# A change to a kernel

A Trainium2 kernel in raw Bass. Each change is traced through the code before it is run; then its result is given, and at the end why.

## The inputs

From the reference program:

~~~python
D_MODEL = 1024
BATCH = 1
SEQ = 128
DEPTH = 2
DEC_BATCH = 1
DEC_SEQ = 512
PAST_LEN = 128
GRID_W = 64
N_HEADS = 16
N_KV_HEADS = 4
HEAD_DIM = D_MODEL // N_HEADS
Q_W = N_HEADS * HEAD_DIM
KV_W = N_KV_HEADS * HEAD_DIM
AXIS_DIM = HEAD_DIM // 2
ROPE_THETA = 10000.0
Q_BLOCK = 128
D_CONV = D_MODEL // 2
CONV_K = 31
N_EXPERTS = 16
N_GROUPS = 4
EXPERTS_PER_GROUP = N_EXPERTS // N_GROUPS
TOP_K = 2
D_EXPERT = D_MODEL // 4
IN_W = Q_W + 2 * KV_W + 2 * D_CONV + 2 * D_MODEL
EPS = 1e-6
kernel_name = "hybrid_prefix_diffusion_gqa_conformer_moe_step"
_drawn_inputs = setup_inputs
def setup_inputs(seed: int = 0) -> dict:
    key = jax.random.key(seed)
    ks = jax.random.split(key, 32)
    f32 = jnp.float32
    def nrm(k, shape, scale):
        return jax.random.normal(k, shape, f32) * scale
    D = D_MODEL
    return {
        'x_prompt': nrm(ks[0], (BATCH, SEQ, D), 1.0),
        'x_sample': nrm(ks[1], (DEC_BATCH, DEC_SEQ, D), 1.0),
        'cache_k': nrm(ks[2], (DEC_BATCH, DEPTH, PAST_LEN, N_KV_HEADS, HEAD_DIM), 1.0),
        'cache_v': nrm(ks[3], (DEC_BATCH, DEPTH, PAST_LEN, N_KV_HEADS, HEAD_DIM), 1.0),
        'c': nrm(ks[4], (DEC_BATCH, D), 1.0),
        'c_ctx': nrm(ks[5], (D,), 1.0),
        'norm1_g': 1.0 + nrm(ks[6], (DEPTH, D), 0.02),
        'w_ada': nrm(ks[7], (DEPTH, D, 6 * D), 0.5 * D ** -0.5),
        'b_ada': nrm(ks[8], (DEPTH, 6 * D), 0.02),
        'w_in': nrm(ks[9], (DEPTH, D, IN_W), D ** -0.5),
        'q_norm_g': 1.0 + nrm(ks[10], (DEPTH, HEAD_DIM), 0.02),
        'k_norm_g': 1.0 + nrm(ks[11], (DEPTH, HEAD_DIM), 0.02),
        'w_attn_o': nrm(ks[12], (DEPTH, Q_W, D), Q_W ** -0.5),
        'conv_w': nrm(ks[13], (DEPTH, CONV_K, D_CONV), CONV_K ** -0.5),
        'conv_b': nrm(ks[14], (DEPTH, D_CONV), 0.02),
        'conv_ln_g': 1.0 + nrm(ks[15], (DEPTH, D_CONV), 0.02),
        'conv_ln_b': nrm(ks[16], (DEPTH, D_CONV), 0.02),
        'w_conv_o': nrm(ks[17], (DEPTH, D_CONV, D), D_CONV ** -0.5),
        'w_out': nrm(ks[18], (DEPTH, D, D), D ** -0.5),
        'norm2_g': 1.0 + nrm(ks[19], (DEPTH, D), 0.02),
        'w_router': nrm(ks[20], (D, N_EXPERTS), D ** -0.5),
        'router_bias': nrm(ks[21], (N_EXPERTS,), 0.01),
        'w_gate': nrm(ks[22], (DEPTH, N_EXPERTS, D, D_EXPERT), D ** -0.5),
        'w_up': nrm(ks[23], (DEPTH, N_EXPERTS, D, D_EXPERT), D ** -0.5),
        'w_down': nrm(ks[24], (DEPTH, N_EXPERTS, D_EXPERT, D), D_EXPERT ** -0.5),
        'final_norm_g': 1.0 + nrm(ks[25], (D,), 0.02),
    }
def setup_inputs(seed=0):
    import zlib
    import numpy as np
    out = dict(_drawn_inputs(seed))
    spreads = {}
    factors = {'cache_k': 3.371,
     'cache_v': 2.797,
     'q_norm_g': 3.439,
     'conv_ln_g': 3.364,
     'conv_ln_b': 6.157,
     'final_norm_g': 2.795}
    for name, (base, spread) in spreads.items():
        noise = np.random.default_rng([zlib.crc32(name.encode()), seed]).standard_normal(out[name].shape)
        drawn = base * np.exp(spread * noise) if base else spread * noise
        out[name] = __import__('jax').numpy.asarray(drawn.astype(out[name].dtype))
    for name, factor in factors.items():
        out[name] = (out[name] * factor).astype(out[name].dtype)
    return out
~~~

## The kernel

This version passes the check below. Parts that the changes do not touch are left out, as marked.

~~~python
import itertools
from contextlib import ExitStack
import numpy as np
import concourse.bass as bass
from concourse import mybir
F32, F32R = mybir.dt.float32, mybir.dt.float32r
U32, I32 = mybir.dt.uint32, mybir.dt.int32
ALU, ACT, AX = mybir.AluOpType, mybir.ActivationFunctionType, mybir.AxisListType
P = 128
D = 1024
DEPTH = 2
KC = D // P
LT, NT = 4, 5
NLAT, NTOK = LT * P, NT * P
# ... lines 15 to 17 left out
QW, KVW = NH * DH, NKV * DH
DC, CCH = 512, 4
TAPS, PAD = 31, 15
NE, NG, EPG, DE = 16, 4, 4, 256
# ... lines 22 to 47 left out
MODW = 4 * 512
NJ = MODW // 512
# ... lines 50 to 71 left out
                sem, section, _ = self.events["drained", name]
                n[section, b] = n.get((section, b), 0) + 1
                self.events["drained", name] = (sem, section, n[section, b])
# ... lines 75 to 77 left out
        before = self.known.count["before"].get(sem, 0)
# ... lines 79 to 90 left out
        self.led, self.sems, self.l, self.steps = ledger, sems, None, 0
    def at(self, *event, previous=False):
        if self.led.known is None:
            return self.sems("uncounted"), 1
        sem, value = self.led.value(event, self.l, previous)
        return self.sems(sem), value
    def up(self, sem, *event, by=1):
        self.led.raised(sem, event or None, by)
        return self.sems(sem), by
    def step(self):
        self.steps += 1
        return self.up("v_step", "v", self.steps)
    def bank(self, name):
        return self.led.banks.get(name, 0) if self.led.known is None else self.led.known.banks[name]
# ... lines 105 to 112 left out
def _build(nc, io, out, ledger, ctx):
    semd = {}
    def sems(name):
        if name not in semd:
            semd[name] = ctx.enter_context(nc.semaphore(name))
        return semd[name]
    base = (nc.sbuf_base + 63) // 64 * 64
    KB = 1024
    R_RAW = base
    R_W = R_RAW + 16 * KB
    R_Q = R_W + 32 * KB
    R_U = R_Q + 20 * KB
    R_A = R_U + 40 * KB
# ... lines 126 to 128 left out
    def at(name, shape, dt, offset):
        return nc.alloc_sbuf_tensor_at(name, shape, dt, offset=offset)
# ... lines 131 to 167 left out
    o_hi = at("o_hi", [P, KC, NTOK], F32R, R_A)
    o_lo = at("o_lo", [P, KC, NTOK], F32R, R_A + 20 * KB)
    sgc = at("sgc", [P, KC, NTOK], F32, R_A + 40 * KB)
    sga = at("sga", [P, NTOK], F32, R_A + 60 * KB + 10752)
    o_t = at("o_t", [P, NT, KC, P], F32, R_Q)
    m_t = at("m_t", [P, KC, NTOK], F32, R_Q)
    cn = at("cn", [P, NT, DC], F32, R_G)
    c_hi = at("c_hi", [P, CCH, NTOK], F32R, R_U)
    c_lo = at("c_lo", [P, CCH, NTOK], F32R, R_U + 10 * KB)
    c_f = at("c_f", [P, 2, NTOK], F32, R_U + 30 * KB)
    m_hi = at("m_hi", [P, KC, NTOK], F32R, R_A)
    m_lo = at("m_lo", [P, KC, NTOK], F32R, R_A + 20 * KB)
    m_tmp = at("m_tmp", [P, 2, NTOK], F32, R_U + 35 * KB)
# ... lines 181 to 183 left out
    a2_row = at("a2_row", [P, 2, D], F32, R_A + 40 * KB)
    b2_row = at("b2_row", [P, 2, D], F32, R_A + 48 * KB)
# ... lines 186 to 192 stand in the diff
    dn_hi = [at(f"dn_hi{i}", [P, 2, D], F32R, R_U + (48 * i + 32) * KB) for i in range(2)]
    dn_lo = [at(f"dn_lo{i}", [P, 2, D], F32R, R_U + (48 * i + 40) * KB) for i in range(2)]
    xe = at("xe", [P, 2, D], F32, R_Q)
    xt_hi = at("xt_hi", [P, KC, P], F32R, R_Q + 8 * KB)
    xt_f = at("xt_f", [P, KC, P], F32, R_Q + 8 * KB)
    xt_lo = at("xt_lo", [P, KC, P], F32R, R_Q + 12 * KB)
    sg = at("sg", [P, DE], F32, R_Q + 16 * KB)
    hx = at("hx", [P, DE], F32, R_Q + 17 * KB)
# ... lines 201 to 203 left out
    ye = at("ye", [P, 2, D], F32, R_W)
    g2_row = at("g2_row", [P, 2, D], F32, R_A + 76 * KB)
    ha_in = at("ha_in", [P, NT, D], F32, R_A + 48 * KB)
    junk1 = at("junk1", [P, D], F32, R_A + 44 * KB)
    y_in = at("y_in", [P, 3, 2, D], F32, R_A)
    fin_row = at("fin_row", [P, D], F32, R_U + 20 * KB)
    junk2 = at("junk2", [P, 2, D], F32, R_A + 60 * KB)
# ... lines 211 to 217 left out
    ident = const("ident", [P, P])
# ... lines 219 to 260 left out
    iot128 = const("iot128", [P, P])
# ... lines 262 to 269 left out
    cnt = routed("cnt", [P, 2 * NT - 1, NE])
# ... lines 271 to 304 left out
    ps = ctx.enter_context(nc.psum_tensor("ps", [P, 8, 512], F32))
    def dram(name, shape, dt=F32):
        return nc.dram_tensor(name, shape, dt, kind="Internal").ap()
# ... lines 308 to 319 left out
        def take(self, name, bank=None):
# ... lines 321 to 345 left out
    def _(eng):
        T = Counts(ledger, sems)
        last = {}
        def fill(name, bank=None):
            b = fills.take(name, bank)
            if b in last:
                eng.wait_ge(*T.at("drained", last[b]))
            last[b] = name
            return b
        mm = nc.tensor.matmul
# ... lines 356 to 373 left out
        for name, by in (("ov_yfull", 1), ("ov_gu", 1), ("ov_xt", 1)):
# ... lines 375 to 377 left out
        for l in layers:
# ... lines 379 to 605 left out
            def conv_columns():
                eng.wait_ge(*T.at("cn"))
                for c in range(CCH):
                    for part, tiles in ((0, range(LT)), (1, (LT,))):
# ... lines 610 to 612 left out
                        ins.then_inc(*T.filled(("cT", c, part)))
# ... lines 614 to 628 left out
            for b8 in range(KC):
# ... lines 630 to 635 left out
                if b8 == 6:
                    b = fill(("blog",))
                    eng.wait_ge(*T.at("drained", ("bw",)))
                    mm(ps[:, b, 0:2 * NE], ones[0:2, :], bwm[:, :, :].rearrange("p i e -> p (i e)"), start=True, stop=True).then_inc(*T.filled(("blog",)))
# ... lines 640 to 643 left out
            def ha_transposes(t, half):
                b = fill(("haT", t, half), 5 + half)
                eng.wait_ge(*T.at("h_a" if half else "h_a0", t))
                for c in range(4):
                    ins = nc.tensor.transpose(ps[:, b, c * P:(c + 1) * P], h_a[:, t, half * 512 + c:half * 512 + 512:4], ident[:, :])
                ins.then_inc(*T.filled(("haT", t, half)))
            def logits(t):
# ... lines 651 to 654 left out
                for half in range(2):
                    eng.wait_ge(*T.at("drained", ("haT", t, half)))
# ... lines 657 to 663 left out
            for nh in range(2):
                for kh in range(2):
# ... lines 666 to 668 left out
                    for t in range(NT):
                        if kh == 0:
                            fill(("wo", nh, t), t)
                        if nh + kh == 2:
                            ha_transposes(t, 0)
                        for c in range(4):
                            k = kh * 4 + c
                            for w, x in MM3:
                                ins = mm(ps[:, t, :], (m_hi, m_lo)[x][:, k, t * P:(t + 1) * P],
                                         (w_hi, w_lo)[w][:, s, c * 512:(c + 1) * 512],
                                         start=(k == 0 and w + x == 0), stop=(k == 7 and w == 1))
                        if kh == 1:
                            ins.then_inc(*T.filled(("wo", nh, t)))
# ... lines 682 to 684 left out
                            logits(t - 2)
                    if kh == 0:
                        ins.then_inc(*T.up("w_used", "w_used", n))
# ... lines 688 to 713 stand in the diff
            def gate_up(i):
                for k in range(KC):
                    for w, x in MM3:
                        ins = mm(ps[:, 2, :], (xt_hi, xt_lo)[x][:, k, :], (gu_hi, gu_lo)[w][i][:, k, :],
                                 start=(k == 0 and w + x == 0), stop=(k == 7 and w == 1))
                return ins
            def h_transposes():
                for c in range(2):
                    ins = nc.tensor.transpose(ps[:, 3, c * P:(c + 1) * P], hx[:, c:DE:2], ident[:, :])
                return ins
            def down(i):
                for half in range(2):
                    for c in range(2):
                        for w, x in MM3:
# ... lines 728 to 737 stand in the diff
                    for c in range(2):
                        ins = mm(ps[:, 4 + half, :], ht_f[:, c, :], e0_dn[:, c, half * 512:(half + 1) * 512], start=(c == 0), stop=(c == 1))
                return ins
            def down_of(e):
                if e:
                    eng.wait_ge(*T.at("y_drained", e - 1))
                if e == 0:
                    eng.wait_ge(*T.at("ht_hi", 0))
                    eng.wait_ge(*T.at("e0_in", 2))
                    down_f().then_inc(*T.up("y_full", "y_full", e))
                    return
# ... lines 749 to 761 stand in the diff
                    gate_up((e + 1) % 2).then_inc(*T.up("gu_full", "gu_full", e))
                xe_transposes(e + 1)
                if e:
# ... lines 765 to 773 left out
            o0 = eng.value_load(start_i[0:1, OVT + 1:OVT + 2], min_val=0, max_val=(DEPTH - 1) * OVT)
            with eng.Fori(0, n_over) as j:
                o = o0 + j + 1
# ... lines 777 to 783 stand in the diff
                eng.wait_ge(sems("ov_raw2"), 16 * o)
                down_f().then_inc(sems("ov_yfull"), 1)
                eng.wait_ge(sems("ov_landed"), 16 * o)
                row_transposes(0).then_inc(sems("ov_xt"), 1)
# ... lines 788 to 814 left out
    def _(eng):
        S = Counts(ledger, sems)
        ledger.section = "before"
        for k in range(KC):
            if k >= 4:
                eng.wait_ge(*S.at("ada_used", "first", k - 4))
            eng.dma_start(raw_slot(k % 4), io["w_ada"][0, k * P:(k + 1) * P, 0:MODW]).then_inc(*S.up(f"w_first{k % 4}", "w_first", k, by=16))
        ledger.section = "layer"
        for l in layers:
            S.l = l
            final = l == DEPTH - 1
            def load(n, *pieces):
                if n < 2:
                    eng.wait_ge(*S.at("w_lo", N_UNITS - 3 + n, previous=True))
                    eng.wait_ge(*S.at("ada_used", "first", 4 + n))
                elif n < U_MOE:
                    eng.wait_ge(*S.at(*raw_free(n - 2 - KC if final and U_GATE <= n < U_GATE + 2 else n - 2)))
                    if n >= U_ADA + 2 * KC and n < U_GATE:
                        eng.sem_inc(sems("passed_S"), 1)
                elif n < U_MOE + 2:
                    eng.wait_ge(*S.at("filled", ("cT", CCH - 1, 1)))
                    eng.sem_inc(sems("passed_S"), 1)
                    eng.wait_ge(*S.at("drained", ("ao", KC - 1, 1)))
                else:
                    eng.wait_ge(*S.at(*raw_free(n - 4)))
                for i, (dst, src) in enumerate(pieces):
                    eng.dma_start(dst, src).then_inc(*S.up(f"w_mod{n % 2}" if U_ADA + 2 * KC <= n < U_GATE else f"w_raw{slot_of(n)}", *(("w_raw", n) if i == len(pieces) - 1 else ()), by=16))
# ... lines 842 to 852 left out
            for u in range(N_ADA):
# ... lines 854 to 858 left out
                load(U_ADA + u, (raw_of(U_ADA + u), io["w_ada"][of, k * P:(k + 1) * P, c0:c0 + MODW]))
            for b8 in range(KC):
                n = gate_units(b8)[0]
                load(n, *((r(n, KC)[:, :, i * P:(i + 1) * P],
                           io["w_in"][l, :, c0 + b8 * P:c0 + (b8 + 1) * P].rearrange("(c p) n -> p c n", p=P))
                          for i, c0 in enumerate((GATE0, GATE0 + D))))
                n = gate_units(b8)[1]
                load(n, (r(n, KC), io["w_attn_o"][l, :, b8 * P:(b8 + 1) * P].rearrange("(c p) n -> p c n", p=P)))
            for j in range(N_CO):
                n = U_CO + j
                load(n, (r(n, CCH), io["w_conv_o"][l, :, j * 256:(j + 1) * 256].rearrange("(c p) n -> p c n", p=P)))
            for nh in range(2):
                for kh in range(2):
                    n = U_OUT + 2 * nh + kh
                    load(n, (r(n, 4), io["w_out"][l, kh * 512:(kh + 1) * 512, nh * 512:(nh + 1) * 512].rearrange("(c p) n -> p c n", p=P)))
            def part(k):
                return ("w_gate", "w_up", "w_down")[k]
# ... lines 876 to 892 stand in the diff
            eng.sem_inc(sems("passed_S"), 1)
            eng.wait_ge(*S.at("gu_full", NE - 2))
            eng.sem_inc(sems("passed_S"), 1)
            n_over = eng.value_load(start_i[0:1, OVT:OVT + 1], min_val=1, max_val=OVT)
            o0 = eng.value_load(start_i[0:1, OVT + 1:OVT + 2], min_val=0, max_val=(DEPTH - 1) * OVT)
            with eng.Fori(0, n_over) as j:
                o = o0 + j + 1
# ... lines 900 to 906 stand in the diff
                over(1)
                eng.wait_ge(*S.at("y_full", NE - 2))
# ... lines 909 to 915 left out
    def expert_part(i, k, hi):
        if k == 2:
            return (dn_lo, dn_hi)[hi][i][:, :, :]
        return (gu_lo, gu_hi)[hi][i][:, :, k * DE:(k + 1) * DE]
# ... lines 920 to 922 left out
    def _(eng):
        A = Counts(ledger, sems)
# ... lines 925 to 931 left out
        for l in layers:
            A.l = l
            final = l == DEPTH - 1
            def hi(n):
# ... lines 936 to 943 left out
                act(w_of(n, 1)[:, 0:k], raw[:, n % 2, 0:k], ACT.Copy).then_inc(*A.up("a_hi", "w_hi", n))
            def hi_expert(n):
                eng.wait_ge(*A.at("w_raw", n))
                act(expert_half(n, 1), expert_raw(n), ACT.Copy).then_inc(*A.up("a_hi", "w_hi", n))
            def results_in(t):
                A.l = l - 1
                eng.dma_start(y_in[:, t % 3, :, :], y_rows[t]).then_inc(*A.up(f"y_in{t}", "y_in", t, by=16))
# ... lines 951 to 965 left out
            def u_hi_of(t):
# ... lines 967 to 969 left out
                act(u_hi[:, :, t * P:(t + 1) * P], ps[:, b:b + 2, :].rearrange("p a (c n) -> p (a c) n", n=P), ACT.Copy).then_inc(*A.up("a_u", "u_hi", t))
            def q_of(nu, t):
                eng.wait_ge(*A.at("filled", ("qkv", nu, t)))
                b = A.bank(("qkv", nu, t))
                act(q_tok[:, t, nu * 512:(nu + 1) * 512], ps[:, b, :], ACT.Copy).then_inc(*A.drained(("qkv", nu, t)))
# ... lines 975 to 1138 left out
            for k in range(KC):
                act(o_hi[:, k, :].rearrange("p (t n) -> p t n", t=NT), o_t[:, :, k, :], ACT.Copy).then_inc(*A.up("a_oh", "o_hi", k))
            def silu_columns():
                for c in range(CCH):
                    if c >= 2:
                        eng.wait_ge(*A.at("c_lo", c - 2))
                    for part, (c0, n) in enumerate(((0, NLAT), (NLAT, P))):
                        eng.wait_ge(*A.at("filled", ("cT", c, part)))
                        b = A.bank(("cT", c, part))
                        act(c_f[:, c % 2, c0:c0 + n], ps[:, b, 0:n], ACT.Silu, bias=lnb[:, c:c + 1], scale=lng[:, c:c + 1]).then_inc(*A.drained(("cT", c, part)))
                    eng.wait_ge(*A.at("drained", ("cT", c, 1)))
                    act(c_hi[:, c, :], c_f[:, c % 2, :], ACT.Copy).then_inc(*A.up("a_c", "c_hi", c))
# ... lines 1151 to 1170 left out
            for j in range(N_CO):
                hi(U_CO + j + 2)
                for b8 in (2 * j, 2 * j + 1):
                    eng.wait_ge(*A.at("merged", b8))
                    act(m_hi[:, b8, :], m_t[:, b8, :], ACT.Copy).then_inc(*A.up("a_m", "m_hi", b8))
# ... lines 1176 to 1179 left out
            for i in range(2):
                eng.dma_start(g1_row[:, i, :], mod_d[i:i + 1, G1:G1 + D].broadcast_to([P, D])).then_inc(*A.up("rows_in", by=16))
            eng.dma_start(h_in[:, :, :], A_hs).then_inc(*A.up("rows_in", "h_in", by=16))
            for i in range(2):
                eng.dma_start(a2_row[:, i, :], mod_d[i:i + 1, SC2:SC2 + D].broadcast_to([P, D])).then_inc(*A.up("rows_in", by=16))
                eng.dma_start(b2_row[:, i, :], mod_d[i:i + 1, SH2:SH2 + D].broadcast_to([P, D])).then_inc(*A.up("rows_in", by=16))
            eng.dma_start(n2_row[:, :], io["norm2_g"][bass.ds(l, 1), :].broadcast_to([P, D])).then_inc(*A.up("rows_in", "n2_in", by=16))
            for n in range(U_OUT + 2, U_MOE):
                hi(n)
            def ha_tr(t, half):
                eng.wait_ge(*A.at("filled", ("haT", t, half)))
                b = A.bank(("haT", t, half))
                if t >= 2 and half == 0:
                    eng.wait_ge(*A.at("hat_used", t - 2))
                act(ha_t[:, t % 2, 4 * half:4 * half + 4, :].rearrange("p c n -> p (c n)"), ps[:, b, :], ACT.Copy).then_inc(*A.drained(("haT", t, half)))
            def spread(t):
                eng.wait_ge(*A.at("h_a", t))
                if t >= 2:
                    eng.wait_ge(*A.at("ss2", t - 2))
# ... lines 1199 to 1224 stand in the diff
                act(sg[:, :], ps[:, 2, 0:DE], ACT.Silu).then_inc(*A.up("sg_ready", "sg_ready", e))
                xt_hi_of(e + 1)
                if e + 2 < NE:
                    hi_expert(UNIT_OF[e + 2, 0])
                eng.wait_ge(*A.at("ht_full", e))
                act((ht_hi if e else ht_f)[:, :, :].rearrange("p c n -> p (c n)"), ps[:, 3, 0:2 * P], ACT.Copy).then_inc(*A.up("ht_hi", "ht_hi", e))
# ... lines 1231 to 1237 left out
            for i in range(2):
                eng.dma_start(g2_row[:, i, :], mod_d[i:i + 1, G2:G2 + D].broadcast_to([P, D])).then_inc(*A.up("g2_in", "g2_in", i, by=16))
            eng.wait_ge(*A.at("y_full", NE - 2))
            eng.dma_start(ha_in[:, :, :], ha_d.rearrange("(t p) d -> p t d", p=P)).then_inc(*A.up("ha_in", "ha_in", by=16))
# ... lines 1242 to 1247 left out
            with eng.Fori(0, n_over) as j:
                o = o0 + j + 1
                eng.wait_ge(sems("ov_gu"), o + 1)
                act(sg[:, :], ps[:, 2, 0:DE], ACT.Silu).then_inc(sems("ov_sg"), 1)
                eng.wait_ge(sems("ov_ht"), o)
                act(ht_f[:, :, :].rearrange("p c n -> p (c n)"), ps[:, 3, 0:2 * P], ACT.Copy).then_inc(sems("ov_hts"), 1)
                eng.wait_ge(sems("ov_xt"), o + 1)
                act(xt_f[:, :, :].rearrange("p (a c) n -> p a (c n)", a=2), ps[:, 0:2, :], ACT.Copy).then_inc(sems("ov_xts"), 1)
# ... lines 1256 to 1258 left out
            for t in range(NT) if final or not ledger.known else ():
                if t >= 3:
                    eng.wait_ge(*A.at("h", t - 3))
                eng.dma_start(y_in[:, t % 3, :, :], y_rows[t]).then_inc(*A.up(f"y_in{t}", "y_in", t, by=16))
    @block.vector
    def _(eng):
        V = Counts(ledger, sems)
# ... lines 1266 to 1270 left out
        eng.sem_inc(*V.up("v_h", by=NT))
# ... lines 1272 to 1290 left out
        for l in layers:
# ... lines 1292 to 1294 left out
            def lo(n):
                eng.wait_ge(*V.at("w_hi", n))
                if n < U_MOE:
# ... lines 1298 to 1302 left out
                    v.tensor_tensor(w_of(n, 0)[:, 0:k], raw[:, n % 2, 0:k], w_of(n, 1)[:, 0:k].bitcast(F32), ALU.subtract).then_inc(*V.up("v_lo", "w_lo", n))
# ... lines 1304 to 1389 left out
            for nu in range(2):
                for t in range(NT):
                    eng.wait_ge(*V.at("drained", ("qkv", nu, t)))
                    half = slice((t % 2) * 512, (t % 2) * 512 + 512)
# ... lines 1394 to 1408 left out
            for t in range(NT):
                eng.wait_ge(*V.at("drained", ("qkv", 2, t)))
                place = slice((t % 4) * KVW, (t % 4 + 1) * KVW)
# ... lines 1412 to 1615 left out
            def conv_norm():
# ... lines 1617 to 1628 left out
                for t in range(NT):
                    eng.wait_ge(*V.at("filled", ("cvT", t)))
                    b = V.bank(("cvT", t))
                    v.tensor_scalar(cn[:, t, :], ps[:, b, :], bag[:, t, 0:1], rstd[:, t:t + 1], ALU.subtract, ALU.mult).then_inc(*V.drained(("cvT", t)))
# ... lines 1633 to 1636 left out
            def c_lows():
                for c in range(CCH):
                    eng.wait_ge(*V.at("c_hi", c))
                    v.tensor_tensor(c_lo[:, c, :], c_f[:, c % 2, :], c_hi[:, c, :].bitcast(F32), ALU.subtract).then_inc(*V.up("v_c", "c_lo", c))
# ... lines 1641 to 1668 left out
            for i in range(2):
                v.tensor_tensor(wr_a[:, i, :, :], wr[:, :, :], c2col[:, i, 1, :].unsqueeze(2).broadcast_to([P, KC, NE]), ALU.mult).then_inc(*V.step())
            ALIAS(("wr_a",), ("v", V.steps))
            def m_lo_of(b8):
                eng.wait_ge(*V.at("m_hi", b8))
                v.tensor_tensor(m_lo[:, b8, :], m_t[:, b8, :], m_hi[:, b8, :].bitcast(F32), ALU.subtract).then_inc(*V.up("v_m", "m_lo", b8))
            for b8 in range(KC):
# ... lines 1676 to 1687 left out
                if b8 == 3:
                    eng.wait_ge(*V.at("filled", ("bw",)))
                    b = V.bank(("bw",))
                    v.tensor_scalar(bwm[:, 0, :], ps[0:2, b, 0:NE], ident[0:2, 0:1], None, ALU.mult).then_inc(*V.step())
                    v.tensor_scalar(bwm[:, 1, :], ps[0:2, b, 0:NE], ident[0:2, 1:2], None, ALU.mult).then_inc(*V.drained(("bw",)))
# ... lines 1693 to 1696 left out
            m_lo_of(KC - 1)
            eng.wait_ge(*V.at("n2_in"))
            eng.wait_ge(*V.at("m_lo", KC - 1))
# ... lines 1700 to 1705 stand in the diff
                eng.wait_ge(*V.at("v", V.steps))
                v.scalar_tensor_tensor(out=u2[:, t, :], in0=h_a[:, t, :], scalar=rstd[:, t:t + 1], in1=a2_row[:, t // LT, :],
                                       op0=ALU.mult, op1=ALU.mult).then_inc(*V.step())
                eng.wait_ge(*V.at("v", V.steps))
                v.tensor_tensor(u2[:, t, :], u2[:, t, :], b2_row[:, t // LT, :], ALU.add).then_inc(*V.up("v_u2", "u2", t))
            for nh in range(2):
                cols = slice(nh * 512, (nh + 1) * 512)
                for t in range(NT):
                    eng.wait_ge(*V.at("filled", ("wo", nh, t)))
                    v.tensor_tensor(h_a[:, t, cols], ps[:, t, :], g1_row[:, t // LT, cols], ALU.mult).then_inc(*V.drained(("wo", nh, t)))
                    eng.wait_ge(*V.at("drained", ("wo", nh, t)))
# ... lines 1717 to 1720 left out
            v.tensor_scalar(first_slot[:, :], iot, float(P), None, ALU.mult).then_inc(*V.step())
            v.tensor_scalar(over_slot[:, :], iot, -float(P), float((NE - 1) * P), ALU.mult, ALU.add).then_inc(*V.step())
            v.tensor_scalar(tile_at[:, :], iot128[:, 0:MAXT], float(P), None, ALU.mult).then_inc(*V.step())
            for x in range(2):
                v.tensor_copy(tok_y[:, 0, x, :], tokid[:, :]).then_inc(*V.step())
                v.tensor_scalar(tok_y[:, 1, x, :], tokid[:, :], float(x * NTOK), None, ALU.add).then_inc(*V.step())
            v.memset(cnt[:, 0:NT - 1, :], 0.0).then_inc(*V.step())
# ... lines 1728 to 1733 stand in the diff
                ins = v.scalar_tensor_tensor(out=lg[:, t, :], in0=ps[:, b, t * NE:(t + 1) * NE], scalar=rstd[:, t:t + 1], in1=blog[:, t // LT, :],
                                             op0=ALU.mult, op1=ALU.add)
                ins.then_inc(*(V.drained(("router",)) if t == NT - 1 else V.step()))
            eng.wait_ge(*V.at("v", V.steps))
            eng.wait_ge(*V.at("drained", ("router",)))
            bc = lambda x: x.unsqueeze(2).broadcast_to([P, NT, NE])
            v.tensor_reduce(ssq[:, 0:NT], lg[:, :, :], axis=AX.X, op=ALU.max).then_inc(*V.step())
            eng.wait_ge(*V.at("v", V.steps))
            v.tensor_tensor(lg[:, :, :], lg[:, :, :], bc(ssq[:, 0:NT]), ALU.subtract).then_inc(*V.step())
# ... lines 1743 to 1750 left out
            v.tensor_tensor(sel[:, :, :], lg[:, :, :], rb[:, :].unsqueeze(1).broadcast_to([P, NT, NE]), ALU.add).then_inc(*V.step())
# ... lines 1752 to 1773 left out
            v.tensor_tensor(tmp16[:, :, :], grpof[:, :].unsqueeze(1).broadcast_to([P, NT, NE]),
                                          bc(ef[:, :, 0]), ALU.is_equal).then_inc(*V.step())
# ... lines 1776 to 1793 left out
            iot3 = iot.unsqueeze(1).broadcast_to([P, NT, NE])
            for x in range(2):
                v.tensor_tensor(msk[:, x, :, :], iot3, bc(ef[:, :, x]), ALU.is_equal).then_inc(*V.step())
                k = V.steps
            eng.wait_ge(*V.at("v", k))
# ... lines 1799 to 1804 stand in the diff
                v.tensor_reduce(wsel[:, x, :], tmp16[:, :, :], axis=AX.X, op=ALU.add).then_inc(*V.step())
                eng.wait_ge(*V.at("v", V.steps))
            v.tensor_tensor(ssq[:, 0:NT], wsel[:, 0, :], wsel[:, 1, :], ALU.add).then_inc(*V.step())
            eng.wait_ge(*V.at("v", V.steps))
            v.reciprocal(ssq[:, 0:NT], ssq[:, 0:NT]).then_inc(*V.step())
# ... lines 1810 to 1818 stand in the diff
            eng.wait_ge(*V.at("v", V.steps))
            v.tensor_scalar(over_cnt[:, :], sca[:, 0, :], float(P), None, ALU.is_gt).then_inc(*V.step())
            for k in range(2, NT):
                eng.wait_ge(*V.at("v", V.steps))
                v.scalar_tensor_tensor(out=over_cnt[:, :], in0=sca[:, 0, :], scalar=float(k * P), in1=over_cnt[:, :], op0=ALU.is_gt, op1=ALU.add).then_inc(*V.step())
# ... lines 1824 to 1826 left out
            src = 1
            for d in (1, 2, 4, 8):
                dst = 3 if src != 3 else 2
                v.tensor_copy(sca[:, dst, 0:d], sca[:, src, 0:d]).then_inc(*V.step())
                v.tensor_tensor(sca[:, dst, d:NE], sca[:, src, d:NE], sca[:, src, 0:NE - d], ALU.add).then_inc(*V.step())
                eng.wait_ge(*V.at("v", V.steps))
                src = dst
            v.tensor_tensor(over_at[:, :], sca[:, src, :], over_cnt[:, :], ALU.subtract).then_inc(*V.step())
            eng.wait_ge(*V.at("v", V.steps))
            v.scalar_tensor_tensor(out=over_at[:, :], in0=over_at[:, :], scalar=float(P), in1=over_slot[:, :], op0=ALU.mult, op1=ALU.add).then_inc(*V.step())
            eng.wait_ge(*V.at("v", V.steps))
            eng.wait_ge(*V.at("filled", ("place",)))
            v.scalar_tensor_tensor(out=tmp16[:, :, :], in0=posp, scalar=float(P), in1=over_all(over_at[:, :]), op0=ALU.is_ge, op1=ALU.mult).then_inc(*V.step())
            v.tensor_tensor(pos[:, :, :], posp, over_all(first_slot[:, :]), ALU.add).then_inc(*V.drained(("place",)))
            eng.wait_ge(*V.at("v", V.steps))
            eng.wait_ge(*V.at("drained", ("place",)))
# ... lines 1843 to 1853 left out
            v.tensor_scalar(tile_of[:, :, :], tile_of[:, :, :], -ROUND, float(P), ALU.add, ALU.mult).then_inc(*V.step())
            eng.wait_ge(*V.at("v", V.steps))
            v.tensor_tensor(row_of[:, :, :], slot[:, :, :], tile_of[:, :, :], ALU.subtract).then_inc(*V.step())
            eng.wait_ge(*V.at("v", V.steps))
            for x in range(2):
                v.tensor_tensor(at_place[:, x, :, :], iot128[:, :].unsqueeze(1).broadcast_to([P, NT, P]),
                                row_of[:, x, :].unsqueeze(2).broadcast_to([P, NT, P]), ALU.is_equal).then_inc(*V.step())
            eng.wait_ge(*V.at("v", V.steps))
            over_tiles = lambda x: x.unsqueeze(2).broadcast_to([P, NT, MAXT])
            for x in range(2):
                v.tensor_tensor(at_tile[:, x, :, 3, :], tile_at[:, :].unsqueeze(1).broadcast_to([P, NT, MAXT]), over_tiles(tile_of[:, x, :]), ALU.is_equal).then_inc(*V.step())
# ... lines 1865 to 1870 left out
            v.tensor_tensor(over_le[:, :, :], sca[:, src:src + 1, :].broadcast_to([P, OVT, NE]),
                            iot128[:, 0:OVT].unsqueeze(2).broadcast_to([P, OVT, NE]), ALU.is_le).then_inc(*V.step())
            eng.wait_ge(*V.at("v", V.steps))
            v.tensor_reduce(start[:, 0:OVT], over_le[:, :, :], axis=AX.X, op=ALU.add).then_inc(*V.step())
            v.tensor_scalar(start[:, OVT:OVT + 1], sca[:, src, NE - 1:NE], 1.0, None, ALU.max).then_inc(*V.step())
            v.tensor_copy(start[:, OVT + 1:OVT + 2], tbase[:, :]).then_inc(*V.step())
            eng.wait_ge(*V.at("v", V.steps))
            v.tensor_scalar(start[:, 0:OVT], start[:, 0:OVT], float(NE - 1), None, ALU.min).then_inc(*V.step())
# ... lines 1879 to 1881 left out
            eng.wait_ge(*V.at("filled", ("table",)))
            b = V.bank(("table",))
            v.tensor_scalar(no_token[:, :], ps[:, b, 3 * MAXT:4 * MAXT], -float(SKIP), float(SKIP), ALU.mult, ALU.add).then_inc(*V.step())
# ... lines 1885 to 1887 left out
            eng.wait_ge(*V.at("filled", ("table",)))
            v.tensor_tensor(tab_u[:, :, 0:MAXT], ps[:, b, 0:2 * MAXT].rearrange("p (f g) -> p f g", f=2),
                            no_token[:, :].unsqueeze(1).broadcast_to([P, 2, MAXT]), ALU.add).then_inc(*V.drained(("table",)))
            ALIAS(("tab",), ("drained", ("table",)))
# ... lines 1892 to 1942 left out
        V.l = None
# ... lines 1944 to 1953 left out
        A = Counts(ledger, sems)
# ... lines 1955 to 1963 left out
    def _(eng):
# ... lines 1965 to 1992 left out
        def bias(g, of):
            src = io["b_ada"][of, (0 if g == "first" else g) * MODW:((0 if g == "first" else g) + 1) * MODW].rearrange("(j n) -> j n", j=NJ)
# ... lines 1995 to 2025 left out
        for l in layers:
# ... lines 2027 to 2065 left out
            def conv_taps(count):
                for c, k in itertools.islice(taps, count):
# ... lines 2068 to 2073 left out
                    else:
                        eng.wait_ge(*G.at("tap", c, k - 1))
                        g_.tensor_tensor(tap_tmp[:, :], glu[:, c, k:k + CO], convw[:, c, k:k + 1].broadcast_to([P, CO]), ALU.mult).then_inc(*G.up("g_tap", "product", c, k))
# ... lines 2077 to 2091 left out
            def inverse_row(h2):
                eng.wait_ge(*G.at("rinv", h2))
                eng.sem_inc(sems("passed_G"), 1)
                g_.tensor_copy(rrow[:, :, :, :], rinv[:, :, :].unsqueeze(3).broadcast_to([P, LT, 2, DH])).then_inc(*G.up("g_rr", "rrow", h2))
# ... lines 2096 to 2130 left out
            eng.wait_ge(*G.at("xe_zero"))
# ... lines 2132 to 2137 left out
            def gather(to, index):
                return eng.indirect_dma_start(out=xe[:, to, :], out_offset=None, in_=u2_d,
                                              in_offset=bass.IndirectOffsetOnAxis(ap=index, axis=0),
                                              bounds_check=NTOK - 1, oob_is_err=False)
            def scatter(of, index):
                return eng.indirect_dma_start(out=y_d, out_offset=bass.IndirectOffsetOnAxis(ap=index, axis=0),
                                              in_=ye[:, of, :], in_offset=None,
                                              bounds_check=2 * NTOK - 1, oob_is_err=False)
            def gather_of(e):
                if e >= 2:
                    eng.wait_ge(*G.at("xt_full", e - 2))
                    eng.sem_inc(sems("passed_G"), 1)
                gather(e % 2, tab_u[:, 0, e:e + 1]).then_inc(*G.up(f"xe_landed{e % 2}", "xe_landed", e, by=16))
            def scatter_of(e):
# ... lines 2152 to 2158 stand in the diff
                    gather_of(e + 3)
                if e:
                    scatter_of(e - 1)
                if e + 1 < NE:
                    lo(UNIT_OF[e + 1, 2])
            eng.wait_ge(*G.at("gu_full", NE - 2))
# ... lines 2165 to 2168 left out
            eng.wait_ge(*G.at("xt_full", NE))
# ... lines 2170 to 2213 left out
def kernel(**inputs):
# ... lines 2215 to 2231 left out
    def program(ledger):
        nc = bacc.Bacc("TRN2", target_bir_lowering=False, num_devices=1)
        io = {k: nc.dram_tensor(f"in_{k}", x.shape, mybir.dt.from_np(x.dtype), kind="ExternalInput").ap() for k, x in arrays.items()}
# ... lines 2235 to 2243 left out
~~~

## The check

Each version is built for the chip and then run in the instruction-level simulator with its race detector on. The run must end, and the outputs must be finite and agree with the reference within bounds. A version can fail by a data race, a semaphore race, a deadlock, NaN or inf, wrong values, a read of memory that it has not written, or a refusal by the build. The simulator fills memory that was never written with NaN and refuses most reads of bytes that still belong to an earlier tile.

## Change 1, to the kernel above

~~~diff
--- before.py
+++ after.py
@@ -186,7 +186,12 @@
     n2_row = at("n2_row", [P, D], F32, R_A + 56 * KB)
     u2 = at("u2", [P, NT, D], F32, R_U)
     ha_t = at("ha_t", [P, 2, KC, P], F32, R_U + 28 * KB)
-    e0_gu = at("e0_gu", [P, 2, KC, DE], F32, R_A + 8 * KB)
+    e0_gu = at("e0_gu", [P, 2, KC, DE], F32, R_W)
+    over_gu = at("over_gu", [P, 2, KC, DE], F32, R_A + 8 * KB)
+    e0_sel = at("e0_sel", [P, NT, P], F32R, R_A + 60 * KB)
+    u2_hi = at("u2_hi", [P, NT, D], F32R, R_A)
+    u2_lo = at("u2_lo", [P, NT, D], F32R, R_A + 20 * KB)
+    e0_pos = at("e0_pos", [P, NT], F32, R_A + 63 * KB)
     e0_dn = at("e0_dn", [P, 2, D], F32, R_A + 40 * KB)
     gu_hi = [at(f"gu_hi{i}", [P, KC, 2 * DE], F32R, R_U + 48 * i * KB) for i in range(2)]
     gu_lo = [at(f"gu_lo{i}", [P, KC, 2 * DE], F32R, R_U + (48 * i + 16) * KB) for i in range(2)]
@@ -688,26 +693,36 @@
             logits(NT - 2)
             ha_transposes(NT - 1, 1)
             logits(NT - 1)
+            def row_transposes(i):
+                for k in range(KC):
+                    ins = nc.tensor.transpose(ps[:, k // 4, (k % 4) * P:(k % 4 + 1) * P], xe[:, i, k:D:KC], ident[:, :])
+                return ins
             eng.wait_ge(*T.at("mask"))
-            b = fill(("place",), 0)
+            b = fill(("place",), 6)
             flat = lambda x: x.rearrange("p t e -> p (t e)")
             for d in range(NT):
                 mm(ps[:, b, 0:NT * NE], (ones if d else tri)[:, :], flat(cnt[:, NT - 1 - d:2 * NT - 1 - d, :]), start=(d == 0), stop=(d == NT - 1))
             eng.wait_ge(*T.at("csum5"))
             mm(ps[:, b, 256:256 + NE], ones[:, :], csum5[:, :], start=True, stop=True).then_inc(*T.filled(("place",)))
+            for b in range(6):
+                eng.wait_ge(*T.at("drained", last[b]))
+            eng.wait_ge(*T.at("u2_lo", NT - 1))
+            eng.wait_ge(*T.at("e0_sel"))
+            for t in range(NT):
+                for x in range(2):
+                    for half in range(2):
+                        ins = mm(ps[:, half, :], e0_sel[:, t, :], (u2_hi, u2_lo)[x][:, t, half * 512:(half + 1) * 512],
+                                 start=(t + x == 0), stop=(t == NT - 1 and x == 1))
+            ins.then_inc(*T.up("e0_rows", "e0_rows"))
+            eng.wait_ge(*T.at("e0_copied"))
+            row_transposes(0).then_inc(*T.up("xt_full", "xt_full", 0))
             eng.wait_ge(*T.at("at_tile"))
-            b = fill(("table",), 1)
+            b = fill(("table",), 7)
             for x in range(2):
                 for t in range(NT):
                     ins = mm(ps[:, b, 0:4 * MAXT], at_place[:, x, t, :], at_tile[:, x, t, :, :].rearrange("p f g -> p (f g)"),
                              start=(x + t == 0), stop=(x == 1 and t == NT - 1))
             ins.then_inc(*T.filled(("table",)))
-            for b in range(8):
-                eng.wait_ge(*T.at("drained", last[b]))
-            def row_transposes(i):
-                for k in range(KC):
-                    ins = nc.tensor.transpose(ps[:, k // 4, (k % 4) * P:(k % 4 + 1) * P], xe[:, i, k:D:KC], ident[:, :])
-                return ins
             def xe_transposes(e):
                 eng.wait_ge(*T.at("xe_landed", e))
                 row_transposes(e % 2).then_inc(*T.up("xt_full", "xt_full", e))
@@ -728,10 +743,10 @@
                             ins = mm(ps[:, 4 + half, :], (ht_hi, ht_lo)[x][:, c, :], (dn_hi, dn_lo)[w][i][:, c, half * 512:(half + 1) * 512],
                                      start=(c == 0 and w + x == 0), stop=(c == 1 and w == 1))
                 return ins
-            def gate_up_f():
+            def gate_up_f(gu):
                 for x in range(2):
                     for k in range(KC):
-                        ins = mm(ps[:, 2, x * DE:(x + 1) * DE], xt_f[:, k, :], e0_gu[:, x, k, :], start=(k == 0), stop=(k == KC - 1))
+                        ins = mm(ps[:, 2, x * DE:(x + 1) * DE], xt_f[:, k, :], gu[:, x, k, :], start=(k == 0), stop=(k == KC - 1))
                 return ins
             def down_f():
                 for half in range(2):
@@ -749,13 +764,14 @@
                 eng.wait_ge(*T.at("ht_split", e))
                 eng.wait_ge(*T.at("w_lo", UNIT_OF[e, 2]))
                 down((e + 1) % 2).then_inc(*T.up("y_full", "y_full", e))
-            xe_transposes(0)
             for e in range(NE):
                 if e == 0:
                     eng.wait_ge(*T.at("xt_hi", 0))
                     eng.wait_ge(*T.at("e0_in", 0))
                     eng.wait_ge(*T.at("e0_in", 1))
-                    gate_up_f().then_inc(*T.up("gu_full", "gu_full", e))
+                    gate_up_f(e0_gu).then_inc(*T.up("gu_full", "gu_full", e))
+                    for b in (6, 7):
+                        eng.wait_ge(*T.at("drained", last[b]))
                 else:
                     eng.wait_ge(*T.at("xt_split", e))
                     eng.wait_ge(*T.at("w_lo", UNIT_OF[e, 1]))
@@ -777,7 +793,7 @@
                 eng.wait_ge(sems("ov_xts"), o)
                 eng.wait_ge(sems("ov_raw0"), 16 * o)
                 eng.wait_ge(sems("ov_raw1"), 16 * o)
-                gate_up_f().then_inc(sems("ov_gu"), 1)
+                gate_up_f(over_gu).then_inc(sems("ov_gu"), 1)
                 eng.wait_ge(sems("ov_h"), o)
                 h_transposes().then_inc(sems("ov_ht"), 1)
                 eng.wait_ge(sems("ov_hts"), o)
@@ -876,17 +892,17 @@
             def unit(e, k):
                 n = UNIT_OF[e, k]
                 load(n, (r(n, (KC, KC, 2)[k]), io[part(k)][l, e, :, :].rearrange("(p c) n -> p c n", p=P)))
-            def first_expert(k):
-                return e0_dn[:, :, :] if k == 2 else e0_gu[:, k, :, :]
+            def whole(gu, k):
+                return e0_dn[:, :, :] if k == 2 else gu[:, k, :, :]
             for e, k in GATE_UP_DOWN[0:4]:
                 unit(e, k)
             eng.wait_ge(*S.at("filled", ("wo", 1, NT - 1)))
             eng.sem_inc(sems("passed_S"), 1)
             for k in range(2):
-                eng.dma_start(first_expert(k), io[part(k)][l, 0, :, :].rearrange("(p c) n -> p c n", p=P)).then_inc(*S.up(f"e0_raw{k}", "e0_in", k, by=16))
+                eng.dma_start(whole(e0_gu, k), io[part(k)][l, 0, :, :].rearrange("(p c) n -> p c n", p=P)).then_inc(*S.up(f"e0_raw{k}", "e0_in", k, by=16))
             eng.wait_ge(*S.at("u2", NT - 1))
             eng.sem_inc(sems("passed_S"), 1)
-            eng.dma_start(first_expert(2), io[part(2)][l, 0, :, :].rearrange("(p c) n -> p c n", p=P)).then_inc(*S.up("e0_raw2", "e0_in", 2, by=16))
+            eng.dma_start(whole(e0_gu, 2), io[part(2)][l, 0, :, :].rearrange("(p c) n -> p c n", p=P)).then_inc(*S.up("e0_raw2", "e0_in", 2, by=16))
             for e, k in GATE_UP_DOWN[4:]:
                 unit(e, k)
             eng.wait_ge(*S.at("starts"))
@@ -900,7 +916,7 @@
                 of = eng.value_load(start_i[0:1, bass.ds(j, 1)], min_val=0, max_val=NE - 1)
                 def over(k):
                     src = io[part(k)][l, bass.ds(of, 1), :, :].rearrange("a (p c) n -> p (a c) n", p=P)
-                    eng.dma_start(first_expert(k), src).then_inc(sems(f"ov_raw{k}"), 16)
+                    eng.dma_start(whole(over_gu, k), src).then_inc(sems(f"ov_raw{k}"), 16)
                 eng.wait_ge(sems("ov_gu"), o)
                 eng.sem_inc(sems("passed_S"), 1)
                 over(0)
@@ -1199,26 +1215,36 @@
                 act(junk2[:, t % 2, :], h_a[:, t, :], ACT.Square, accum_out=ssq[:, t:t + 1]).then_inc(*A.up("a_ss", "ss2", t))
                 eng.wait_ge(*A.at("ss2", t))
                 act(std[:, t:t + 1], ssq[:, t:t + 1], ACT.Sqrt, bias=eps[:, :], scale=1.0 / D).then_inc(*A.up("a_ss", "std2", t))
+            def u2_hi_of(t):
+                eng.wait_ge(*A.at("u2", t))
+                act(u2_hi[:, t, :], u2[:, t, :], ACT.Copy).then_inc(*A.up("a_u2", "u2_hi", t))
             for t in range(NT):
                 ha_tr(t, 0)
                 if t >= 1:
                     spread(t - 1)
                     ha_tr(t - 1, 1)
             spread(NT - 1)
+            eng.wait_ge(*A.at("filled", ("wo", 1, NT - 1)))
+            for t in range(NT - 1):
+                u2_hi_of(t)
             ha_tr(NT - 1, 1)
             eng.dma_start(ha_d.rearrange("(t p) d -> p t d", p=P), h_a[:, :, :]).then_inc(*A.up("ha_out", "ha_out", by=16))
-            eng.wait_ge(*A.at("u2", NT - 1))
+            u2_hi_of(NT - 1)
             eng.dma_start(u2_d.rearrange("(t p) d -> p t d", p=P), u2[:, :, :]).then_inc(*A.up("u2_st", "u2_out", by=16))
             eng.wait_ge(*A.at("lg_shift"))
             act(lg[:, :, :], lg[:, :, :], ACT.Exp).then_inc(*A.up("a_rt", "lg_exp"))
             eng.wait_ge(*A.at("ha_out"))
             act(xe[:, :, :], ident[:, 0:1].unsqueeze(2).broadcast_to([P, 2, D]), ACT.Copy, scale=0.0).then_inc(*A.up("a_xe", "xe_zero"))
             eng.wait_ge(*A.at("u2_out"))
+            eng.wait_ge(*A.at("u2_lo", NT - 1))
             hi_expert(UNIT_OF[1, 0])
             hi_expert(UNIT_OF[1, 1])
             def xt_hi_of(e):
                 eng.wait_ge(*A.at("xt_full", e))
                 act((xt_hi if 0 < e < NE else xt_f)[:, :, :].rearrange("p (a c) n -> p a (c n)", a=2), ps[:, 0:2, :], ACT.Copy).then_inc(*A.up("xt_hi", "xt_hi", e))
+            eng.wait_ge(*A.at("e0_rows"))
+            eng.wait_ge(*A.at("xe_zero"))
+            act(xe[:, 0, :].rearrange("p (a n) -> p a n", a=2), ps[:, 0:2, :], ACT.Copy).then_inc(*A.up("a_xe", "e0_copied"))
             xt_hi_of(0)
             for e in range(NE):
                 eng.wait_ge(*A.at("gu_full", e))
@@ -1700,6 +1726,9 @@
             for i in range(2):
                 v.scalar_tensor_tensor(out=a2_row[:, i, :], in0=a2_row[:, i, :], scalar=1.0, in1=n2_row[:, :], op0=ALU.add, op1=ALU.mult).then_inc(*V.step())
                 k = V.steps
+            def u2_lo_of(t):
+                eng.wait_ge(*V.at("u2_hi", t))
+                v.tensor_tensor(u2_lo[:, t, :], u2[:, t, :], u2_hi[:, t, :].bitcast(F32), ALU.subtract).then_inc(*V.up("v_u2_lo", "u2_lo", t))
             def u2_of(t):
                 eng.wait_ge(*V.at("std2", t))
                 v.reciprocal(rstd[:, t:t + 1], std[:, t:t + 1]).then_inc(*V.step())
@@ -1728,6 +1757,8 @@
             k_fixed = V.steps
             eng.wait_ge(*V.at("h_a", NT - 1))
             u2_of(NT - 1)
+            for t in range(2):
+                u2_lo_of(t)
             eng.wait_ge(*V.at("filled", ("router",)))
             b = V.bank(("router",))
             for t in range(NT):
@@ -1799,6 +1830,17 @@
             v.tensor_tensor(cnt[:, NT - 1:, :], msk[:, 0, :, :], msk[:, 1, :, :], ALU.add).then_inc(*V.up("v_mask", "mask"))
             eng.wait_ge(*V.at("mask"))
             v.tensor_reduce(csum5[:, :], cnt[:, NT - 1:, :].rearrange("p t e -> p e t"), axis=AX.X, op=ALU.add).then_inc(*V.up("v_mask", "csum5"))
+            v.tensor_scalar(e0_pos[:, :], cnt[:, NT - 1:, 0], -float(2 * NTOK), float(2 * NTOK), ALU.mult, ALU.add).then_inc(*V.step())
+            for t in range(2, NT):
+                u2_lo_of(t)
+            eng.wait_ge(*V.at("filled", ("place",)))
+            b = V.bank(("place",))
+            posp = ps[:, b, 0:NT * NE].rearrange("p (t e) -> p t e", e=NE)
+            eng.wait_ge(*V.at("v", V.steps))
+            v.tensor_tensor(e0_pos[:, :], e0_pos[:, :], posp[:, :, 0], ALU.add).then_inc(*V.step())
+            eng.wait_ge(*V.at("v", V.steps))
+            v.tensor_tensor(e0_sel[:, :, :], iot128[:, :].unsqueeze(1).broadcast_to([P, NT, P]),
+                            e0_pos[:, :].unsqueeze(2).broadcast_to([P, NT, P]), ALU.is_equal).then_inc(*V.up("v_mask", "e0_sel"))
             for x in range(2):
                 v.tensor_tensor(tmp16[:, :, :], msk[:, x, :, :], lg[:, :, :], ALU.mult).then_inc(*V.step())
                 eng.wait_ge(*V.at("v", V.steps))
@@ -1810,9 +1852,6 @@
             eng.wait_ge(*V.at("v", V.steps))
             v.tensor_tensor(wsel[:, :, :], wsel[:, :, :], ssq[:, 0:NT].unsqueeze(1).broadcast_to([P, 2, NT]), ALU.mult).then_inc(*V.step())
             eng.wait_ge(*V.at("v", V.steps))
-            eng.wait_ge(*V.at("filled", ("place",)))
-            b = V.bank(("place",))
-            posp = ps[:, b, 0:NT * NE].rearrange("p (t e) -> p t e", e=NE)
             over_all = lambda x: x.unsqueeze(1).broadcast_to([P, NT, NE])
             eng.wait_ge(*V.at("v", k_fixed))
             v.tensor_copy(sca[:, 0, :], ps[:, b, 256:256 + NE]).then_inc(*V.step())
@@ -2152,7 +2191,7 @@
                 eng.wait_ge(*G.at("y_drained", e))
                 eng.sem_inc(sems("passed_G"), 1)
                 scatter(e % 2, tab_u[:, 1, e:e + 1]).then_inc(*G.up(f"y_sent{e % 2}", "y_sent", e, by=16))
-            for e in range(3):
+            for e in range(1, 3):
                 gather_of(e)
             for e in range(NE):
                 if e + 3 <= NE:
~~~

### Trace

1. The hunks.
- SBUF: `e0_gu` moves to R_W (16 KiB). `over_gu` takes R_A+8..24 KB. New: `e0_sel` F32R at R_A+60 KB (2560 B), `u2_hi` R_A+0..20, `u2_lo` R_A+20..40, `e0_pos` R_A+63 KB (20 B).
- PE: "place" to bank 6, "table" to bank 7; drain of banks 0..5; selection matmuls into banks 0,1 raise "e0_rows"; `row_transposes(0)` waits "e0_copied".
- PE: `gate_up_f(gu)`; `xe_transposes(0)` removed; drain of 6,7 after the first gate_up; overflow uses `over_gu`.
- SP: `whole(gu, k)` replaces `first_expert`.
- ACT: `u2_hi_of`, a wait on "u2_lo", copy of banks 0,1 into `xe[:, 0, :]`.
- DVE: `u2_lo_of`, `e0_pos`, `e0_sel`; the wait on "place" and `posp` move earlier.
- POOL: `gather_of(0)` removed.

2. Who else holds `u2_hi`/`u2_lo` bytes? `m_hi`, `m_lo`, read by the wo matmuls. ACT waits `("filled", ("wo", 1, NT - 1))` before `u2_hi_of(0)`; the Trainium skill, "PSUM — Partial Sum Buffer", states that matmuls complete in program order. `u2_lo_of(t)` waits "u2_hi" t and inherits this. `g1_row`, `h_in`, `h_a` are declared in omitted lines. Later occupants: `gu_hi[1]` = R_U+48..64 KB = R_A+8..24, `gu_lo[1]` = R_A+24..40. Expert e uses buffer (e+1)%2: expert 1 uses buffer 0 (R_U), expert 2 buffer 1. `hi_expert(UNIT_OF[2, 0])` comes on ACT after the wait "gu_full" 0, raised behind the selection matmuls. Closed for the hi half; its lo half follows "w_hi".

3. `u2` (R_U+0..20) is overwritten by `hi_expert(UNIT_OF[1, 0])` in `gu_hi[0]` (R_U+0..16). Its new reader `u2_lo_of` is covered by the added wait `("u2_lo", NT - 1)`; the five increments on "v_u2_lo" come from one FIFO engine, t = 0,1 then 2,3,4, so value 5 means all. `u2_hi_of(4)` precedes `u2_lo_of(4)` by its wait. The `gu_lo[0]` write at R_U+16 follows "w_hi". The removed `wait ("u2", NT - 1)` before the `u2_d` store survives inside `u2_hi_of(NT - 1)`.

4. `e0_sel` at R_A+61440..64000, `e0_pos` at 64512..64532. `junk2` = R_A+60..68 KB covers both, written by `spread(t)` on ACT. DVE's `u2_of(4)` waits "std2" 4, which follows "ss2" 4 on the same semaphore "a_ss", so all Squares are done. Later: `dn_hi[0]` = R_U+32..40, `dn_lo[0]` = R_U+40..48 = R_A+0..8 KB, which overlaps `u2_hi` tiles 0,1. Is the write of `dn_lo[0]` after the selection matmuls? POOL's loop at e=0: `gather_of(3)`, then `lo(UNIT_OF[1, 2])`. `gather_of(3)` waits "xt_full" 1, raised after "e0_rows". Ordered. `ha_in` (R_A+48..68) waits "y_full" 14. `e0_dn` at R_A+40..48 touches neither.

5. `e0_gu` at R_W..+16 KB. The load waits for wo(1,4) filled, so the matmul reads of `w_hi`/`w_lo` are finished, and their writers precede those reads. The placement of `w_hi`, `w_lo` and `expert_raw` is left out; if a raw expert slot lay in R_W+0..16 KB it would collide, and the printed lines do not show it. `ye` is R_W+0..8 KB, overlapping `e0_gu[:, 0]`. `ye` receives down results, after "y_full" 0, which PE raises after `gate_up_f(e0_gu)`; the writing line is omitted. In the overflow loop `over_gu` has the old address, behind "gu_full" 14 (expert 14 is the last user of buffer 1), and `ye` stays apart from it.

6. Deadlock around the router. ACT now blocks on "u2" 0..3 before `ha_tr(4, 1)`. `u2_of(t)` needs "std2" t, already issued by ACT. The calls for t<4 sit in omitted lines 1717-1720, before `u2_of(NT - 1)`, none of it printed as waiting on the router. DVE `u2_lo_of(0), (1)` need `u2_hi` 0,1, issued ahead of `ha_tr(4,1)`. Then PE `logits(4)` gets its drain, DVE gets "router". `u2_lo_of(2..4)`: `u2_hi_of(4)` precedes the "lg_shift" wait on ACT. No cycle.

7. Deadlock around place and table. PE: "mask", fill bank 6 (last = ("haT", 4, 1), drained by ACT), "csum5", filled "place". Banks 0..5 drain: wo groups, haT half 0 and possibly "router", drained by DVE before "mask". DVE: "place" filled, `e0_sel`, then on to "at_tile" with no wait on PE beyond "place". ACT reaches "e0_rows" after "lg_shift", "ha_out", "u2_out", "u2_lo" 4 and two `hi_expert` waiting on "w_raw"; those units are in `GATE_UP_DOWN[0:4]` or follow waits already met. PE then: "e0_copied", transposes, "at_tile", fill bank 7, gate_up 0, drains of 6,7 (DVE, needing only filled "table"). POOL's gathers need the table only. The chain is acyclic.

8. PSUM banks 0,1. Each holds one group of N=512 fp32: start at t=0,x=0 for each half, in different banks, so neither start clears the other. Ten matmuls per bank. ACT reads after "e0_rows"; the transposes wait "e0_copied"; `xt_hi_of(0)` waits "xt_full" 0; `xe_transposes(1)` follows PE's wait "xt_hi" 0. Banks 2..5 were drained before use; DVE reads only 6 and 7 meanwhile. If "router" sits in bank 7, `fill` waits its drain. Within bank 6 DVE is the only reader.

9. `xe[:, 0, :]` (R_Q+0..4 KB). The copy waits "xe_zero". Next writer: `gather_of(2)`, waiting "xt_full" 0. With gather 0 gone, "xe_landed0" loses one increment of 16 per layer; ledger values adapt. The raw `ov_` semaphores are not touched by the hunk. "xt_full" 0 is still raised once, first. On "a_xe": xe_zero then e0_copied; on "v_mask": mask, csum5, e0_sel; one engine each, in order.

10. DVE neighbours. `e0_pos` reads `cnt` after the wait "mask". The add waits "v" steps and "place"; `e0_sel` waits again. The next instruction writes `tmp16` and reads `msk`, `lg`, unrelated. One PSUM input only in the add, strided. Removed waits reappear earlier on the same engine.

11. Values. `e0_pos` = 1280·(1−cnt) + position: cnt=1 gives the position, cnt=0 gives at least 1280, matching no iota 0..127. Positions ≥128 match nothing and go to overflow. `e0_sel[p, t, j]` = 1 where token (t,p) holds slot j; lhsT.T @ rhs gives slot j × 512 features, summed over t. 0/1 is exact; hi+lo rebuilds `u2` closely. Empty slots get 0, as from `xe_zero`. Slot for expert 0 is `posp + first_slot` = posp + 0, the same row as the table scatters.

12. Operands. Both matmul operands are F32R tiles written under their names by ACT or DVE, K=128, M=128, output a full bank from partition 0. `e0_sel` and `u2_hi/lo` are fully written over t = 0..4 before PE's waits. The ACT copy shapes are [P,2,512] on both sides.

13. No fault follows from the printed lines. The riskiest printed accesses are `dn_lo[0]` over `u2_hi`, closed by `gather_of(3)`'s wait on "xt_full" 1, and `e0_gu` in R_W, closed by the wait on ("wo", 1, NT−1). The remaining risk is a race with buffers declared in omitted lines. The forecast is a pass.

Verdict before the run: it passes the check (chance of passing: 66 in 100).

### Result

The version passed the check.

## Why change 1 passed

A near version failed with a data race:

~~~text
RaceCondition: Single-core race (core 0)
READ(e0_pos_108) without proper synchronization with prior op WRITE(e0_pos_108) which is DVE instruction #656, but this READ is only synchronized with DVE instructions through #655.
Prior Instruction I-15105 : DVE TensorScalarPtr out=[dt.float32@e0_pos_108_set:[[5, 128], [1, 5]]] in=[dt.float32@cnt_184_set+64:[[144, 128], [16, 5]], -1280, 1280] op0=AluOpType.mult reverse0=False op1=AluOpType.add reverse1=False apply_transpose=False is_tensor_scalar_addr=False is_scalar_tensor_tensor=False is_tensor_tensor_scan=False negate_second_output=False  update:S[v_step]++1
[cut]
~~~

From that version to this one:

~~~diff
--- before.py
+++ after.py
@@ -1837,4 +1837,5 @@
             b = V.bank(("place",))
             posp = ps[:, b, 0:NT * NE].rearrange("p (t e) -> p t e", e=NE)
+            eng.wait_ge(*V.at("v", V.steps))
             v.tensor_tensor(e0_pos[:, :], e0_pos[:, :], posp[:, :, 0], ALU.add).then_inc(*V.step())
             eng.wait_ge(*V.at("v", V.steps))
~~~

The place where the near version broke is the two-step build of `e0_pos` on VectorE. A `tensor_scalar` writes it from `cnt` and raises "v_step". Later `v.tensor_tensor(e0_pos[:, :], e0_pos[:, :], posp[:, :, 0], ALU.add)` reads it. The line `eng.wait_ge(*V.at("v", V.steps))` just before the add orders the two.

The near version lacked only that line. Its message names the write: I-15105, out `e0_pos_108`, input `cnt`, immediates -1280 and 1280, DVE instruction #656. The read was synchronized only through #655. The message is cut before the reader is printed. The only other printed reader of `e0_pos`, the `is_equal` that writes `e0_sel`, waits on the "v" steps in both versions, so the reader is the add.

The other waits in between do not reach #656. ("filled", ("place",)) goes back through "csum5", the instruction issued just before the write. The "u2_hi" waits go back to older "u2" steps.

The rule behind the message: on VectorE, a read of what the same engine wrote needs a wait or an explicit drain that covers the write. The Trainium skill, "VectorE: DVE Perf Modes", states that the drain does not make a same-engine read-after-write safe. It also measured that one intervening DVE instruction removed the stale read. Three `u2_lo_of` instructions stand between these two, so the checker is stricter than that measurement. The near version on a chip: not run.

The trace in hindsight. Step 10 decided it: "The add waits "v" steps and "place"" names the line that the near version lacked. Step 13 ranked two other accesses as riskiest and omitted this pair.

Step 7 is false in two places, and neither changes the verdict. ("haT", t, 0) in bank 5 is drained by ACT in `ha_tr`, not by DVE. POOL's gathers need more than the table: POOL waits "xe_zero" before them, and `gather_of(e)` waits "xt_full" e − 2 for e ≥ 2. 

Steps 2, 4, 5, 6 and 7 rested on left-out lines: the places of `g1_row`, `h_in` and `h_a`, POOL's `lo`, `expert_raw`, the writer of `ye`, the `u2_of` calls for t<4, and the order in `GATE_UP_DOWN`. Step 9's "ledger values adapt" was a guess.

The pass settles these for the simulator only: no race from `e0_gu` in R_W, no deadlock around the router, and values within bounds.

To carry over. When a change adds two VectorE instructions of which the second reads what the first wrote, check that a wait or an explicit drain before the read covers the write. A wait on another engine's event covers the VectorE instructions only up to the newest one that this other engine had waited for, itself or through others, before the event.
